# A change to a kernel

A Trainium2 kernel in raw Bass. Each change is traced through the code before it is run; then its result is given, and at the end why.

## The inputs

From the reference program:

~~~python
D_MODEL = 1024
BATCH = 1
SEQ = 512
DEPTH = 2
RET_HEADS = 4
RET_DK = 128
RET_DV = 128
RET_CHUNK = 128
ROPE_BASE = 10000.0
GDN_HEADS = 4
GDN_DK = 128
GDN_DV = 128
GDN_CHUNK = 64
SHORT_CONV = 4
RET_WIDTH = RET_HEADS * RET_DV
GDN_WIDTH = GDN_HEADS * GDN_DV
MIX0_OUT = RET_WIDTH + GDN_WIDTH
MIX0_SPLITS = (RET_HEADS * RET_DK, RET_HEADS * RET_DK, RET_WIDTH, RET_WIDTH,
               GDN_HEADS * GDN_DK, GDN_HEADS * GDN_DK, GDN_WIDTH, GDN_WIDTH,
               GDN_HEADS, GDN_HEADS)
MIX0_IN = sum(MIX0_SPLITS)
D_RNN = D_MODEL
LRU_BLOCKS = 8
LRU_BLOCK = D_RNN // LRU_BLOCKS
LRU_CONV = 4
LRU_C = 8.0
D_FF = ((8 * D_MODEL // 3 + 127) // 128) * 128
FFN_CONV = 3
EPS = 1e-6
N_EVEN = (DEPTH + 1) // 2
N_ODD = DEPTH // 2
HEAD_DIM = 64
SB_HEADS = 8
SWA_HEADS = 8
SWA_KV_HEADS = 2
WINDOW = 128
BLOCK = 128
D_FF_2 = 4 * D_MODEL
ROPE_THETA = 10000.0
NORM_EPS = 1e-6
N_BRANCHES = 2
SB_WIDTH = SB_HEADS * HEAD_DIM
SWA_Q_WIDTH = SWA_HEADS * HEAD_DIM
def setup_inputs(seed=0):
    out = dict(first_inputs(seed))
    for name, value in second_inputs(seed + 1).items():
        if name != "x":
            out[name + "_2"] = value
    return out
def setup_inputs(seed=0):
    import zlib
    import numpy as np
    out = dict(_drawn_inputs(seed))
    spreads = {}
    factors = {'gdn_out_gain': 4.845,
     'lru_b_a': 8.0,
     'lru_b_x': 8.0,
     'ffn_conv_b': 4.536,
     'mix_norm_g_2': 4.674,
     'q_norm_g_2': 8.0,
     'k_norm_g_2': 8.0,
     'sinks_2': 8.0}
    for name, (base, spread) in spreads.items():
        noise = np.random.default_rng([zlib.crc32(name.encode()), seed]).standard_normal(out[name].shape)
        drawn = base * np.exp(spread * noise) if base else spread * noise
        out[name] = __import__('jax').numpy.asarray(drawn.astype(out[name].dtype))
    for name, factor in factors.items():
        out[name] = (out[name] * factor).astype(out[name].dtype)
    return out
~~~

## The kernel

This version passes the check below. Parts that the changes do not touch are left out, as marked.

~~~python
import numpy as np
import concourse.bass as bass
import concourse.mybir as mybir
F32 = mybir.dt.float32
F32R = mybir.dt.float32r
BF16 = mybir.dt.bfloat16
ALU = mybir.AluOpType
ACT = mybir.ActivationFunctionType
AX = mybir.AxisListType
P = 128
T = 512
D = 1024
KT = D // P
TC = T // P
HEADS = 4
DK = 128
FF_TILES = 22
LRU_TILES = 8
LAYERS2 = 2
MLP_GROUPS = 4
EPS = 1e-6
NEG = -1e30
LEVELS = 7
RAW = 4
SPLIT = 3
AHEAD = 2
FIRST_SPLITS = (0, 1, 4)
KEPT_GATES = 4
X_PARTS = 8
UW = KT * P
PARTS = KT // 2
FF_GROUPS = [(0, 8), (8, 8), (16, 6)]
KEY_AT = [0, T, 2 * T - P, 3 * T - 3 * P]
KEYS = 4 * T - 6 * P
LRU_ORDER = [("lru_x", m) for m in range(6)] + [("lru_ax", 0), ("lru_x", 6), ("lru_x", 7)]
LRU_ORDER += [("lru_gate", 0), ("lru_gate", 1), ("lru_ax", 1)] + [("lru_gate", m) for m in range(2, LRU_TILES)]
def vector_layout():
    cols, at = {}, 0
    for name, n in (("norm_mix", 2 * KT), ("norm_ffn", 2 * KT), ("norm_final", KT),
                    ("gdn_conv", 4 * 12), ("gdn_gain", 1), ("a_log", HEADS), ("dt_bias", HEADS),
                    ("lru_conv", 4 * 8), ("lru_conv_b", 8), ("lru_b_a", 8), ("lru_b_x", 8),
                    ("lru_lambda", 8), ("ffn_conv", 2 * 3 * 44), ("ffn_conv_b", 2 * 44),
                    ("mix_norm2", 3 * KT), ("mlp_norm2", 2 * KT), ("q_gain2", 2), ("k_gain2", 2),
                    ("sinks2", 2 * 8)):
        cols[name] = at
        at += n
    return cols, at
VEC, NVEC = vector_layout()
CONST_W = (("ident", P), ("ones", P), ("halves", P), ("tri_le", P),
           ("levels", LEVELS * P), ("sb_mask", P), ("swa_mask", 3 * P), ("cos128", T), ("sin128", T),
           ("cos64", T), ("sin64", T), ("ret_decay", HEADS * T))
CON, NCON = {}, 0
for _n, _w in CONST_W:
    CON[_n] = (NCON, _w)
    NCON += _w
# ... lines 56 to 66 stand in the diff
    def ffn(layer):
        out = []
        for first, n in FF_GROUPS:
            out += [("up", layer, i, j) for i in range(first, first + n) for j in range(2)]
            out += [("down", layer, first, m) for m in range(KT)]
        return out
    units += ffn(0)
    units += LRU_ORDER
    units += [("lru_out", m) for m in range(KT)]
    units += ffn(1)
    for layer in range(LAYERS2):
        units += [("kv", layer, n) for n in range(2)]
        units += [("pair", layer, 0, n) for n in range(3)]
        units += beside_pairs(layer)
        units += [("merge", layer, m, n) for m in range(KT) for n in range(2 if m < KEPT_GATES else 0, 3)]
        units += [("out2", layer, m) for m in range(KT)]
        for g in range(MLP_GROUPS):
            units += [("mlp_up", layer, g, i) for i in range(KT)]
            units += [("mlp_down", layer, g, m) for m in range(KT)]
    return units
ORDER = unit_order()
UNIT = {name: n for n, name in enumerate(ORDER)}
N_UNITS = len(ORDER)
def unit_bank(name):
    kind, *at = name
    if kind == "ba":
        return 2
    if kind == "mix" and at[0] == 0:
        return (0, 1, 4)[at[1] % 3]
    if kind in ("mix", "merge", "pair", "kv"):
        return at[-1] % 2
    return (2 * at[1] + at[2] if kind == "up" else at[-1]) % 4
EARLY_Y, LATE_Y = (0, 1, 4, 5, 2, 6), (3, 7)
MIX_OUT_BLOCKS = [(m, kk) for m in range(KT) for kk in EARLY_Y] + [(m, kk) for m in range(KT) for kk in LATE_Y]
LATE_BANK = (0, 1, 5, 6, 2, 3, 4, 7)
BANK = {name: unit_bank(name) for name in ORDER}
for _layer in range(LAYERS2):
    for _n in range(3):
        BANK["pair", _layer, 0, _n] = (3, 4, 1)[_n]
    for _n, _name in enumerate(beside_pairs(_layer)):
        BANK[_name] = _n % 2
class Done:
    def __init__(self, sem, plan):
        self.sem, self.plan, self.n = sem, plan, 0
    def mark(self, *event):
        self.n += 1
        self.plan[event] = self.n
        return self.sem, 1
    def at(self, *event):
        return self.sem, self.plan.get(event, 1)
# ... lines 117 to 121 left out
    def mark(self):
        return self.sem, 1
    def at(self, u):
        return self.sem, u + 1
class Arena:
    def __init__(self, nc, name, base):
        self.nc, self.name, self.at = nc, name, base
    def take(self, name, shape, dt=F32):
        size = int(np.prod(shape[1:])) * (2 if dt == BF16 else 4)
        t = self.nc.alloc_sbuf_tensor_at(f"{name}_{self.name}", shape, dt, offset=self.at)
        self.at += -(-size // 32) * 32
        return t
class Kernel:
    def __init__(self, nc, plans, wstream, w_vec, w_con, xT, out):
        self.nc = nc
        self.wstream, self.w_vec, self.w_con, self.xT, self.out = wstream, w_vec, w_con, xT, out
        self.pe_done = Done(nc.alloc_semaphore("pe_done"), plans.setdefault("pe", {}))
        self.act_done = Done(nc.alloc_semaphore("act_done"), plans.setdefault("act", {}))
# ... lines 140 to 173 left out
        self.scale = sbuf("scale", [P, T])
        self.base = arena.at
        self.lru_g = Arena(nc, "k", gates_at).take("lru_g", [P, KT, T])
        self.bank = [nc.alloc_psum_tensor(f"bank{b}", [P, T], F32) for b in range(8)]
        self.ident, self.ones, self.halves = (self.con[:, CON[n][0]:CON[n][0] + P] for n in ("ident", "ones", "halves"))
    def vcol(self, name, i=0, n=1):
        at = VEC[name] + i
        return self.vec[:, at:at + n]
    def const(self, name):
        at, w = CON[name]
        return self.w_con[:, at:at + w]
def mixer_memory(k):
    take = Arena(k.nc, "mix", k.base).take
# ... lines 187 to 193 left out
    k.land_r = [take(f"land_r{j}", [P, T]) for j in range(4)]
    k.mq, k.mk, k.mv = [[take(f"{n}{j}", [P, T]) for j in range(2)] for n in ("q", "k", "v")]
    k.vt_r = take("vt_r", [P, TC, P])
    k.pj = take("pj", [P, KEYS])
    k.mg, k.mrot, k.k_sq = [take(n, [P, T]) for n in ("g", "rot", "k_sq")]
    k.q_sq = k.sq2[:, 1, :]
    k.taps = [take("tap", [P, T])[:], k.pj[:, 0:T], k.pj[:, T:2 * T]]
    k.dec, k.decb, k.expg = [take(n, [P, T]) for n in ("dec", "decb", "expg")]
    k.um, k.xs, k.inv, k.invT = [take(n, [P, T]) for n in ("um", "xs", "inv", "invT")]
    k.kb, k.kt = [take(n, [P, T]) for n in ("kb", "kt")]
    k.state, k.vnew = take("state", [P, P]), take("vnew", [P, P])
    k.mix_lands = [k.mpad[1][:, 3:], k.mpad[0][:, 3:], k.mpad[2][:, 3:], k.gate_d[:]]
    k.mix_lands += [k.land_r[n][:] for n in (2, 0, 1, 3)]
def ffn_memory(k, arena):
    return ([arena.take(f"fpad{j}", [P, T + 2]) for j in range(2)], [arena.take(f"cv{j}", [P, T]) for j in range(2)])
def lru_memory(k):
    take = Arena(k.nc, "lru", k.base).take
    k.lpad = [take(f"pad{j}", [P, T + 3]) for j in range(2)]
    k.xr, k.rr, k.aa = take("xr", [P, LRU_TILES, T]), take("rr", [P, LRU_TILES, T]), take("aa", [P, LRU_TILES, T])
    k.aa2, k.th = take("aa2", [P, 2, T]), take("th", [P, 2, T])
    k.ii = take("ii", [P, 2, T])
    k.c8, k.half_b = take("c8", [P, 3, LRU_TILES]), take("half_b", [P, 2, LRU_TILES])
def attention_memory(k):
    arena = Arena(k.nc, "att", k.base)
    take = arena.take
    k.kept, k.zeros = take("kept", [P, 2, T + 8]), take("zeros", [P, 8])
    k.id_b, k.mask_b = take("id_b", [P, P], BF16), take("mask_b", [P, 4 * P], BF16)
    k.cos64, k.sin64 = take("cos", [P, T]), take("sin", [P, T])
    k.both_gains = take("both_gains", [P, KT])
    k.gates = take("gates", [P, KEPT_GATES, 2, T])
    shared = arena.at
    k.ffn_mem[1] = ffn_memory(k, arena)
    k.ssum2, k.masks = take("ssum2", [P, T]), take("masks", [P, 4 * P])
    arena.at = shared
    k.lands = [take(n, [P, T]) for n in ("land_q", "land_k", "land_v", "land_w")]
    k.aq = take("q", [P, T])
    k.vt = take("vt", [P, TC, P])
    k.stick_w, k.keep = take("stick_w", [P, 2, T]), take("keep", [P, 2, T])
    k.stick_wT = take("stick_wT", [P, 2, T])
    k.wq, k.wo = [take(n, [P, T]) for n in ("wq", "wo")]
    k.wk = k.wq
# ... lines 235 to 241 stand in the diff
    k.zk, k.zwk = take("zk", [P, 2, T]), take("zwk", [P, 2, T])
    arena.at = shared
    k.rel = take("rel", [P, 2, T])
def memory(k):
    k.ffn_mem = {0: ffn_memory(k, Arena(k.nc, "ffn", k.base))}
    mixer_memory(k)
    lru_memory(k)
    attention_memory(k)
class Fill:
    def __init__(self, units, piece):
        self.units, self.piece, self.at = list(units), piece, 0
    def part(self, n=1):
        for _ in range(n):
            if self.at < PARTS * len(self.units):
                n_unit, at = divmod(self.at, PARTS)
                self.piece(n_unit, self.units[n_unit], at)
                self.at += 1
    def rest(self):
        self.part(PARTS * len(self.units) - self.at)
CONV_ORDER = (1, 0, 2)
def head_shares(hd):
    return (3, 2, 2, 2, 1) if hd + 1 < HEADS else (2, 1, 1, 1, 1)
def interleave(*tasks):
    order = sorted((first + (last - first) * (i + 1) / n, j)
                   for j, (_, n, first, last) in enumerate(tasks) for i in range(n))
    for _, j in order:
        next(tasks[j][0], None)
    for steps, *_ in tasks:
        assert next(steps, None) is None
STICK_ORDER = [(half, i) for half in range(2) for i in reversed(range(TC))]
TILES = len(STICK_ORDER)
ALL_TILES = PAIRS * TILES
STICK_LAG = 3
STICK_SLOTS = 3 * (ALL_TILES + STICK_LAG)
PAIR_SLOTS = 3 * TILES
HALF_AT = (10, 22)
WINDOW_SLOTS = PAIR_SLOTS * (PAIRS - 1) + HALF_AT[1] + 12
def filling(fill, parts):
    for _ in range(parts - 1):
        fill.part()
        yield
    fill.part()
def layer_tasks(stick, window, fill):
    return ((stick, STICK_SLOTS, 0, STICK_SLOTS / WINDOW_SLOTS), (window, WINDOW_SLOTS, 0, 1),
            (filling(fill, len(fill.units) * PARTS), len(fill.units) * PARTS, 0, 1))
def window_slots():
    for t in range(WINDOW_SLOTS):
        yield [(m, t - PAIR_SLOTS * m) for m in range(PAIRS)]
def ret_scores(k, j):
    b, at = ((2, 0), (3, 0), (5, 0), (5, 2 * P))[j]
    return k.bank[b][:, at:at + T - j * P]
def seen_keys(i):
    return (i + 1) * P
def z_view(k, n, i):
    return k.bank[2 + n % 2][:, 0:seen_keys(i)]
def wq_sums(k):
    return k.bank[3][:, T - 2 * TC:T].rearrange("p (n h) -> p n h", n=TC)
def score_view(k, n):
    return k.bank[6 + n // 2][:, (n % 2) * 2 * P:(n % 2) * 2 * P + 2 * P]
def ch(x, c):
    return x[:, c * P:c * P + P]
def head_rows(half):
    return slice(half * 64, half * 64 + 64), slice(64 - half * 64, 128 - half * 64)
def by_tile(x):
    return x[:].rearrange("p (c i) -> p c i", c=TC)
def pe_program(k):
    pe, bank = k.nc.tensor, k.bank
    act_done, dve_done, unit_done, lo_done = k.act_done, k.dve_done, k.unit_done, k.lo_done
    mark = k.pe_done.mark
    emptied = {}
    def product(dst, slot, b, rh, rl, start, stop):
        wh = k.w_hi[:, slot, b * P:b * P + P]
        wl = k.w_lo[:, slot, b * P:b * P + P]
        pe.matmul(dst, wh, rh, start=start, stop=False)
        pe.matmul(dst, wh, rl, start=False, stop=False)
        return pe.matmul(dst, wl, rh, start=False, stop=stop)
    def blocks(u, b, ks, xh, xl, K, made=None):
        if ks[0] == 0:
            pe.wait_ge(*lo_done.at(u))
            if b in emptied:
                by, event = emptied[b]
                pe.wait_ge(*by.at(*event))
        for kk in ks:
            if made:
                pe.wait_ge(*dve_done.at(*made(kk)))
            mm = product(bank[b][:], u % SPLIT, kk, xh[:, kk, :], xl[:, kk, :], kk == 0, kk == K - 1)
        if ks[-1] == K - 1:
            mm.then_inc(*unit_done.mark())
    def project(name, xh, xl, event, K=KT):
        u = UNIT[name]
        blocks(u, BANK[name], range(K), xh, xl, K)
        emptied[BANK[name]] = (dve_done, (event, u))
    def wave(names, xh, xl, event, made, K=KT, between=None):
        for n, name in enumerate(names[:AHEAD]):
            blocks(UNIT[name], BANK[name], range(K - 1), xh, xl, K, made if n == 0 else None)
        if between:
            between()
        for n, name in enumerate(names[:AHEAD]):
            blocks(UNIT[name], BANK[name], [K - 1], xh, xl, K, made if n == 0 else None)
            emptied[BANK[name]] = (dve_done, (event, UNIT[name]))
        for name in names[AHEAD:]:
            project(name, xh, xl, event, K)
# ... lines 344 to 576 left out
    pe.wait_ge(*act_done.at("scale", "lru"))
# ... lines 578 to 601 left out
    def stick(layer):
        def values(pair):
            pe.wait_ge(*dve_done.at("fill", UNIT["pair", layer, pair, 2]))
            if pair > 0:
                pe.wait_ge(*act_done.at("stick_wT", layer, pair * TILES - 1))
            for c in range(TC):
                mm = pe.transpose(ch(bank[4], c), ch(k.lands[2], c), k.ident)
            mm.then_inc(*mark("v_t", layer, pair))
        def logits(g):
            half, i = STICK_ORDER[g % TILES]
            if g % TILES == 0:
                pe.wait_ge(*dve_done.at("qk", layer, g // TILES))
            if g >= 2:
                pe.wait_ge(*act_done.at("stick_keep", layer, g - 2))
            z = z_view(k, g, i)
            pe.matmul(z, ch(k.aq, i), k.zk[:, half, 0:seen_keys(i)], start=True, stop=False)
            pe.matmul(ch(z, i), k.id_b[:], k.mask_b[:, 0:P], start=False, stop=True).then_inc(*mark("z", layer, g))
        def turned(g):
            pe.wait_ge(*k.pool_done.at("stick_w", layer, g))
            pe.wait_ge(*(act_done.at("stick_wT", layer, g - 1) if g % TILES else act_done.at("vt", layer, g // TILES)))
            for s in range(STICK_ORDER[g % TILES][1] + 1):
                mm = pe.transpose(ch(bank[4], s), ch(k.stick_w[:, g % 2], s), k.ident)
            mm.then_inc(*mark("stick_wT", layer, g))
        def output(g):
            half, i = STICK_ORDER[g % TILES]
            r = slice(half * 64, half * 64 + 64)
            if g % TILES == 0 and g > 0:
                pe.wait_ge(*dve_done.at("att_y", layer, g // TILES - 1))
            pe.wait_ge(*act_done.at("stick_wT", layer, g))
            for s in range(i + 1):
                mm = pe.matmul(bank[5][r, i * P:i * P + P], k.vt[:, s, r], ch(k.stick_wT[:, g % 2], s), start=s == 0,
                               stop=s == i)
            mm.then_inc(*mark("att_o", layer, g))
        for g in range(ALL_TILES + STICK_LAG):
            if g >= 3:
                output(g - 3)
            if g >= 2 and (g - 2) % TILES == 0 and g - 2 < ALL_TILES:
                values((g - 2) // TILES)
            yield
            if 2 <= g < ALL_TILES + 2:
                turned(g - 2)
            yield
            if g < ALL_TILES:
                logits(g)
            yield
    def window(layer):
        def sums(m):
            pe.wait_ge(*act_done.at("wq_sq", layer, m))
            for n in range(TC):
                mm = pe.matmul(wq_sums(k)[:, n, :], ch(k.sq, n), k.halves[:, 0:P:64], start=True, stop=True)
            mm.then_inc(*mark("wq_sum", layer, m))
        def scores(m, half):
            if half == 0:
                pe.wait_ge(*dve_done.at("wq", layer, m))
            if half == 1 or m > 0:
                pe.wait_ge(*act_done.at("wo", layer, m - 1 + half, 1 - half))
            for n in range(TC):
                s = score_view(k, n)
                if n == 0:
                    pe.matmul(s[:, 0:P], k.id_b[:], k.mask_b[:, P:2 * P], start=True, stop=True)
                    pe.matmul(s[:, P:2 * P], k.id_b[:], k.mask_b[:, 3 * P:4 * P], start=True, stop=False)
                    mm = pe.matmul(s[:, P:2 * P], k.wq[:, 0:P], k.zwk[:, half, 0:P], start=False, stop=True)
                else:
                    pe.matmul(s, k.id_b[:], k.mask_b[:, 2 * P:4 * P], start=True, stop=False)
                    mm = pe.matmul(s, k.wq[:, n * P:n * P + P], k.zwk[:, half, (n - 1) * P:(n + 1) * P],
                                   start=False, stop=True)
            mm.then_inc(*mark("scores", layer, m, half))
        def turned(m, half):
            pe.wait_ge(*dve_done.at("probs", layer, m, half))
            for n in range(TC):
                for s in range(2):
                    to = ((n % 2) * 2 + s) * P
                    mm = pe.transpose(bank[6 + n // 2][:, to:to + P], k.p_t[:, n, s * P:s * P + P], k.ident)
            mm.then_inc(*mark("pT", layer, m, half))
        def output(m, half):
            r = slice(half * 64, half * 64 + 64)
            pe.wait_ge(*act_done.at("pT", layer, m, half))
            seen = k.pT[:].rearrange("p n s -> p (n s)")
            for n in range(TC):
                to = min((n + 2) * P, T)
                mm = pe.matmul(bank[6][r, n * P:to], k.wvt[:, n, r], seen[:, (2 * n + 1) * P:(n + 1) * P + to],
                               start=n == 0, stop=n == 3, skip_group_check=True)
# ... lines 684 to 695 stand in the diff
            yield
    def attention(layer):
        stage = ("att", 1) if layer == 1 else "final"
        wave([("kv", layer, n) for n in range(2)], k.x_hi, k.x_lo, "fill", x_made(stage),
             between=(lambda: sum_squares(bank[7][:], k.ssum, stage)) if layer == 1 else final_sums)
        first = Fill([("pair", layer, 0, n) for n in range(3)], fill_piece)
        first.part(4)
        pe.wait_ge(*dve_done.at("fill", UNIT["kv", layer, 1]))
        if layer == 1:
            pe.wait_ge(*act_done.at("scale", ("att", 1)))
        for c in range(TC):
            mm = pe.transpose(ch(bank[7], c), ch(k.wo, c), k.ident)
        mm.then_inc(*mark("wv_t", layer))
        pe.wait_ge(*act_done.at("wk_sq", layer))
        pe.matmul(bank[6][:], k.halves, k.sq, start=True, stop=True).then_inc(*mark("wk_sum", layer))
        first.rest()
        interleave(*layer_tasks(stick(layer), window(layer), Fill(beside_pairs(layer), fill_piece)))
    def merge(layer):
        for m in range(KT):
            j = m % 2
            for gate in range(2 if m >= KEPT_GATES else 0):
                project(("merge", layer, m, gate), k.x_hi, k.x_lo, "gate")
            u = UNIT["merge", layer, m, 2]
            pe.wait_ge(*lo_done.at(u))
            if m >= 2:
                pe.wait_ge(*dve_done.at("merged", layer, m - 2))
            for b in range(KT):
                if m == 0:
                    pe.wait_ge(*dve_done.at("att_y", layer, b))
                mm = product(bank[2 + 2 * j + b // 4][:], u % SPLIT, b, k.y_hi[:, b, :], k.y_lo[:, b, :],
                             b % 4 == 0, b % 4 == 3)
            mm.then_inc(*unit_done.mark())
    for layer in range(LAYERS2):
        attention(layer)
        merge(layer)
        for b in (2, 3):
            emptied[b] = (dve_done, ("merged", layer, KT - 2))
        wave([("out2", layer, m) for m in range(KT)], k.m_hi, k.m_lo, "added", lambda kk: ("merged_lo", layer, kk))
        for g in range(MLP_GROUPS):
            ups = [("mlp_up", layer, g, i) for i in range(KT)]
            if g == 0:
# ... lines 737 to 743 left out
def act_program(k):
    act, bank, vcol = k.nc.scalar, k.bank, k.vcol
    pe_done, act_done, dve_done, unit_done = k.pe_done, k.act_done, k.dve_done, k.unit_done
    hi_done, mark, now = k.hi_done, act_done.mark, act_done.now
    def w_split():
# ... lines 749 to 754 left out
        act.activation(k.w_hi[:, u % SPLIT, :], k.raw[:, u % RAW, :], ACT.Copy).then_inc(*hi_done.mark())
# ... lines 756 to 760 left out
    def inverse_root(dst, src, scale, *event):
        act.activation(dst, src, ACT.Ln, scale=scale, bias=k.eps_col[:]).then_inc(*mark())
        act.wait_ge(*now())
        act.activation(dst, dst, ACT.Exp, scale=-0.5).then_inc(*mark(*event))
    def norm(stage):
        ln_exp_tables()
        act.wait_ge(*pe_done.at("norm", stage))
        inverse_root(k.scale[:], bank[7][:], 1.0 / D, "scale", stage)
    def summing(stage):
        return k.pool_done if stage == ("ffn", 0) else dve_done
    def next_x(stage, m, gain, both_gains=False):
        act.activation(k.x_hi[:, m, :], k.h[:, m, :], ACT.Copy, scale=gain).then_inc(*mark("x_hi", stage, m))
# ... lines 773 to 775 left out
        if both_gains:
            if m >= 2:
                act.wait_ge(*dve_done.at("ssum2", stage, m - 1))
            act.activation(k.rstd[:] if m > 0 else k.ssum2[:], k.h[:, m, :], ACT.Square,
                           scale=vcol("norm_final", m)).then_inc(*mark("h_sq2", stage, m))
    def down(units, stage=None, gain=None, gain_at=0, both_gains=False):
# ... lines 782 to 806 left out
    def taps(hd, j):
# ... lines 808 to 813 left out
        act.activation(dst[:], k.mpad[j][:, 3:], ACT.Copy, scale=vcol("gdn_conv", w0 + 3)).then_inc(*mark())
        for s in range(3):
            act.activation(k.taps[s], k.mpad[j][:, s:s + T], ACT.Copy,
                           scale=vcol("gdn_conv", w0 + s)).then_inc(*mark("taps", hd, j))
# ... lines 818 to 830 left out
    act.activation(k.t8[1][:], k.t8[1][:], ACT.Exp, scale=-1.0).then_inc(*mark())
    act.wait_ge(*now())
    act.activation(k.t8[1][:], k.t8[1][:], ACT.Ln, bias=1.0).then_inc(*mark())
    act.activation(k.neg_a[:], vcol("a_log", 0, HEADS), ACT.Exp).then_inc(*mark("neg_a"))
# ... lines 835 to 837 left out
    act.activation(k.col["egl"][:], bank[7][:, 0:HEADS * TC].rearrange("p (h c) -> p h c", h=HEADS),
                   ACT.Exp).then_inc(*mark())
    act.activation(k.col["kscale"][:], k.col["gc"][:], ACT.Exp).then_inc(*mark())
    act.activation(k.col["tail"][:], k.col["tail"][:], ACT.Exp).then_inc(*mark("tail"))
# ... lines 842 to 849 left out
    def norm_root(hd, which):
        dst, b = (k.k_sq[:], 7) if which == "k" else (k.q_sq, 5 if hd > 0 else 3)
        act.wait_ge(*pe_done.at(which + "_sum", hd))
        inverse_root(dst, bank[b][:], 1.0, which + "_root", hd)
# ... lines 854 to 860 left out
    def mixer_head(hd, fill):
# ... lines 862 to 864 left out
        at = CON["ret_decay"][0] + hd * T
        act.dma_start(k.decay[:], k.w_con[:, at:at + T]).then_inc(k.decay_loaded, 16)
        act.wait_ge(*dve_done.at("dec_log", hd))
        act.activation(k.dec[:], k.dec[:], ACT.Exp).then_inc(*mark("dec", hd))
        act.activation(k.expg[:], bank[5][:], ACT.Exp).then_inc(*mark("expg", hd))
        fill.part(share[0])
        act.wait_ge(*dve_done.at("fill", UNIT["mix", hd, 7]))
        act.activation(k.mg[:], k.gate_d[:], ACT.Silu).then_inc(*mark("gate", hd))
        act.activation(k.land_r[3][:], k.land_r[3][:], ACT.Silu).then_inc(*mark("gate_r", hd))
        act.wait_ge(*pe_done.at("vr_t", hd))
        act.activation(k.vt_r[:], by_tile(bank[2]), ACT.Copy).then_inc(*mark("vr_t", hd))
        fill.part(share[1])
        fill.part(share[2])
        for lev in range(1, LEVELS):
            act.wait_ge(*pe_done.at("xs", hd, lev))
            act.activation(k.xs[:], bank[4][:], ACT.Copy).then_inc(*mark("xs", hd, lev))
# ... lines 881 to 891 left out
        act.activation(k.mv[hd % 2][:], bank[4][:], ACT.Copy).then_inc(*mark("us", hd))
        act.activation(k.mk[hd % 2][:], bank[5][:], ACT.Copy).then_inc(*mark("wt", hd))
        for c in range(TC):
            fill.part()
            if c == 0:
# ... lines 897 to 900 left out
                act.activation(k.mrot[:], bank[2][:], ACT.Copy).then_inc(*mark("ret", hd))
            if c == 1:
                act.wait_ge(*pe_done.at("ret_sum", hd))
                inverse_root(k.rstd[:], bank[3][:], 1.0 / DK, "ret_root", hd)
# ... lines 905 to 909 left out
        inverse_root(k.rstd[:], bank[2][:], 1.0 / DK, "o_root", hd)
        act.activation(k.y_hi[:, hd, :], k.mrot[:], ACT.Copy).then_inc(*mark("mix_y", hd))
        act.wait_ge(*dve_done.at("o", hd))
        act.activation(k.y_hi[:, hd + HEADS, :], k.mv[hd % 2][:], ACT.Copy).then_inc(*mark("mix_y", hd + HEADS))
# ... lines 914 to 923 left out
    def conv_ffn(layer, next_stage, next_gain, next_at):
        norm(("ffn", layer))
        pad, cv = k.ffn_mem[layer]
        for first, n in FF_GROUPS:
            for i in range(first, first + n):
                for j in range(2):
# ... lines 930 to 935 left out
                    act.activation(cv[j][:], pad[j][:, 2:], ACT.Identity, scale=vcol("ffn_conv", m * 3 + layer * 132 + 2),
# ... lines 937 to 941 left out
                act.activation(k.y_hi[:, i - first, :], cv[1][:], ACT.Copy).then_inc(*mark("ffn_y", layer, i))
# ... lines 943 to 948 left out
    act.activation(k.c8[:, 0, :], k.c8[:, 0, :], ACT.Exp, scale=-1.0).then_inc(*mark())
# ... lines 950 to 954 left out
    def lru_tap(m):
        act.wait_ge(*dve_done.at("pad", UNIT["lru_x", m]))
        act.activation(k.xr[:, m, :], k.lpad[m % 2][:, 3:], ACT.Identity, scale=vcol("lru_conv", m * 4 + 3),
                       bias=vcol("lru_conv_b", m)).then_inc(*mark("lru_tap", m))
    def lru_x_hi(m):
        act.wait_ge(*dve_done.at("lru_conv", m))
        act.activation(k.y_hi[:, m, :], k.xr[:, m, :], ACT.Copy).then_inc(*mark("lru_xr", m))
    def lru_ri(half, four):
        for n in range(4 * four, 4 * four + 4):
# ... lines 964 to 968 left out
            if n % 2 == 0:
                act.activation(k.rr[:, m, :], bank[4 + n % 4][:], ACT.Tanh, scale=0.5,
                               bias=k.half_b[:, 0, m:m + 1]).then_inc(*mark("lru_ri", half * 8 + n))
            else:
                if m >= 2:
                    act.wait_ge(*dve_done.at("lru_ix", m - 2))
                act.activation(k.ii[:, m % 2, :], bank[4 + n % 4][:], ACT.Tanh, scale=0.5,
# ... lines 976 to 978 left out
    def lru_decay(m):
# ... lines 980 to 982 left out
        act.activation(k.aa[:, m, :], k.rr[:, m, :], ACT.Exp, scale=k.c8[:, 1, m:m + 1],
# ... lines 984 to 986 left out
        act.activation(k.aa2[:, j, :], k.rr[:, m, :], ACT.Exp, scale=k.c8[:, 2, m:m + 1],
                       bias=k.c8[:, 2, m:m + 1]).then_inc(*mark())
        act.activation(k.th[:, j, :], k.rr[:, m, :], ACT.Tanh, scale=k.c8[:, 0, m:m + 1],
                       bias=k.c8[:, 0, m:m + 1]).then_inc(*mark("lru_tanh", m))
    def lru_sqrt(half):
        for m in range(half * 4, half * 4 + 4, 2):
            act.wait_ge(*dve_done.at("lru_root", m + 1))
            both = k.rr[:, m:m + 2, :]
            act.activation(both, both, ACT.Sqrt, scale=0.25).then_inc(*mark("lru_sqrt", m))
# ... lines 996 to 1002 left out
    def lru_y(m):
        act.wait_ge(*dve_done.at("lru_out", m))
        act.activation(k.y_hi[:, m, :], k.xr[:, m, :], ACT.Copy).then_inc(*mark("lru_y", m))
# ... lines 1006 to 1059 left out
    act.wait_ge(*dve_done.at("both_gains"))
    conv_ffn(1, "final", "norm_final", 0)
    ln_exp_tables()
    act.wait_ge(*pe_done.at("norm", "final"))
    inverse_root(k.rstd[:], bank[7][:], 1.0 / D, "rstd", "final")
    act.wait_ge(*dve_done.at("scale_sq"))
    inverse_root(k.scale[:], k.scale[:], 1.0 / D, "scale", "final")
    def stick(layer):
        sigmoid_tables()
        for g in range(ALL_TILES + STICK_LAG):
            if g >= 2 and (g - 2) % TILES == 0:
                pair = (g - 2) // TILES
                if pair > 0:
                    act.wait_ge(*pe_done.at("att_o", layer, g - 3))
                if pair < PAIRS:
                    act.wait_ge(*pe_done.at("v_t", layer, pair))
                    act.activation(k.vt[:], by_tile(bank[4]), ACT.Copy).then_inc(*mark("vt", layer, pair))
                if pair > 0:
                    act.activation(k.y_hi[:, pair - 1, :], bank[5][:], ACT.Copy).then_inc(*mark("att_y", layer, pair - 1))
            yield
            if 2 <= g < ALL_TILES + 2:
                seen = seen_keys(STICK_ORDER[(g - 2) % TILES][1])
                act.wait_ge(*pe_done.at("stick_wT", layer, g - 2))
                if g >= 4:
                    act.wait_ge(*pe_done.at("att_o", layer, g - 4))
                act.activation(k.stick_wT[:, g % 2, 0:seen], bank[4][:, 0:seen],
                               ACT.Copy).then_inc(*mark("stick_wT", layer, g - 2))
            yield
            if g < ALL_TILES:
                half, i = STICK_ORDER[g % TILES]
                act.wait_ge(*pe_done.at("z", layer, g))
                if g >= 2:
                    act.wait_ge(*pe_done.at("stick_wT", layer, g - 2))
                z = z_view(k, g, i)
                act.activation(k.keep[:, g % 2, 0:seen_keys(i)], z, ACT.Sigmoid, scale=-1.0).then_inc(*mark())
                act.activation(k.stick_w[:, g % 2, 0:seen_keys(i)], z,
                               ACT.Sigmoid).then_inc(*mark("stick_keep", layer, g))
            yield
    def window(layer):
        def squares(m):
            act.wait_ge(*dve_done.at("fill", UNIT["pair", layer, m, 3]))
            act.activation(k.sq, k.lands[3][:], ACT.Square).then_inc(*mark("wq_sq", layer, m))
# ... lines 1102 to 1125 stand in the diff
                                           ACT.Copy).then_inc(*mark("pT", layer, m, half))
                    if at == HALF_AT[half] + 9:
                        r = slice(half * 64, half * 64 + 64)
                        act.wait_ge(*pe_done.at("wo", layer, m, half))
                        act.activation(k.wo[r, :], bank[6][r, :], ACT.Copy).then_inc(*mark("wo", layer, m, half))
                if at == HALF_AT[1] + 10:
                    act.wait_ge(*act_done.at("wo", layer, m, 1))
                    act.activation(k.y_hi[:, m + 4, :], k.wo[:], ACT.Copy).then_inc(*mark("att_y", layer, m + 4))
            yield
    def attention(layer):
        for n in range(2):
            act.wait_ge(*unit_done.at(UNIT["kv", layer, n]))
            w_split()
        first = Fill([("pair", layer, 0, n) for n in range(3)], fill_piece)
        act.wait_ge(*dve_done.at("fill", UNIT["kv", layer, 1]))
        act.activation(k.sq, k.wk[:], ACT.Square).then_inc(*mark("wk_sq", layer))
        act.wait_ge(*pe_done.at("wv_t", layer))
        act.activation(k.wvt[:], by_tile(bank[7]), ACT.Copy).then_inc(*mark("wvt", layer))
        first.part(4)
        act.wait_ge(*pe_done.at("wk_sum", layer))
        if layer == 0:
            act.wait_ge(*dve_done.at("h_final"))
        inverse_root(k.rstd[:], bank[6][:], 1.0 / 64, "wk_root", layer)
        first.rest()
        interleave(*layer_tasks(stick(layer), window(layer), Fill(beside_pairs(layer), fill_piece)))
    def merge(layer):
        for m in range(KT):
            j = m % 2
            g = k.gates[:, m] if m < KEPT_GATES else k.g_t[:, j]
            for gate in range(2):
                u = UNIT["merge", layer, m, gate]
                if m >= KEPT_GATES:
                    act.wait_ge(*unit_done.at(u))
                    w_split()
                act.wait_ge(*dve_done.at("gate" if m >= KEPT_GATES else "fill", u))
                act.activation(g[:, gate, :], g[:, gate, :], ACT.Sigmoid).then_inc(*mark("gates", layer, m, gate))
            act.wait_ge(*unit_done.at(UNIT["merge", layer, m, 2]))
            w_split()
            act.wait_ge(*dve_done.at("merged", layer, m))
            act.activation(k.m_hi[:, m, :], g[:, 0, :], ACT.Copy).then_inc(*mark("merged_hi", layer, m))
    for layer in range(LAYERS2):
        attention(layer)
        merge(layer)
        down([("out2", layer, m) for m in range(KT)], ("mlp", layer), "mlp_norm2", layer * KT)
        norm(("mlp", layer))
        for g in range(MLP_GROUPS):
            for i in range(KT):
# ... lines 1173 to 1178 left out
                act.activation(k.y_hi[:, i, :], k.rel[:, j, :], ACT.Copy).then_inc(*mark("mlp_y", layer, g, i))
# ... lines 1180 to 1188 left out
def dve_program(k):
    dve, bank, vcol = k.nc.vector, k.bank, k.vcol
    pe_done, act_done, dve_done, unit_done = k.pe_done, k.act_done, k.dve_done, k.unit_done
    mark, now = dve_done.mark, dve_done.now
# ... lines 1193 to 1212 left out
    def norm(stage):
        dve.wait_ge(*act_done.at("scale", stage))
    def scaled(dst, src, *event):
        return dve.tensor_tensor(dst, src, k.scale[:], ALU.mult).then_inc(*mark(*event))
    def down(units, stage=None, gain=None, gain_at=0, both_gains=False):
# ... lines 1218 to 1237 left out
    def fill_piece(n, name, at):
# ... lines 1239 to 1243 left out
        if hd > 0 and n == 3:
            dve.wait_ge(*act_done.at("gate", hd - 1))
# ... lines 1246 to 1547 left out
    for half in range(2):
# ... lines 1549 to 1558 left out
    dve.tensor_tensor(k.scale[:], k.rstd[:], k.rstd[:], ALU.mult).then_inc(*mark())
    dve.wait_ge(*now())
    dve.tensor_tensor(k.scale[:], k.scale[:], bank[6][:], ALU.mult).then_inc(*mark("scale_sq"))
    dve.wait_ge(*act_done.at("scale", "final"))
    dve.tensor_tensor(k.scale[:], k.scale[:], k.rstd[:], ALU.mult).then_inc(*mark("scale_final"))
# ... lines 1564 to 1568 left out
    def queries_and_keys(layer, pair):
        at = (layer, pair)
        dve.wait_ge(*dve_done.at("fill", UNIT["pair", layer, pair, 1]))
        dve.tensor_copy(k.aq[:], k.lands[0][:]).then_inc(*mark())
        for half in range(2):
# ... lines 1574 to 1576 left out
    def stick(layer):
        for g in range(ALL_TILES + STICK_LAG):
# ... lines 1579 to 1590 left out
            if g > 2 and (g - 2) % TILES == 0:
                pair = (g - 2) // TILES - 1
                dve.wait_ge(*act_done.at("att_y", layer, pair))
                dve.tensor_tensor(k.y_lo[:, pair, :], bank[5][:], k.y_hi[:, pair, :].bitcast(F32),
                                  ALU.subtract).then_inc(*mark("att_y", layer, pair))
            yield
            yield
    def rope(dst, rot, *event):
        for a in range(0, P, 64):
            lo, hi = slice(a, a + 32), slice(a + 32, a + 64)
            dve.wait_ge(*now())
            dve.tensor_tensor(rot[lo, :], dst[hi, :], k.sin64[hi, :], ALU.mult).then_inc(*mark())
            dve.wait_ge(*now())
            dve.tensor_tensor(rot[hi, :], dst[lo, :], k.sin64[lo, :], ALU.mult).then_inc(*mark())
            yield
        dve.wait_ge(*now())
        dve.tensor_tensor(dst[:], dst[:], k.cos64[:], ALU.mult).then_inc(*mark())
        dve.wait_ge(*now())
        dve.tensor_tensor(dst[:], dst[:], rot[:], ALU.add).then_inc(*mark(*event))
        yield
    def window(layer):
        def keys():
            dve.wait_ge(*act_done.at("wk_root", layer))
            dve.wait_ge(*now())
            dve.scalar_tensor_tensor(k.wk[:], k.wk[:], vcol("k_gain2", layer), k.rstd[:], ALU.mult,
                                     ALU.mult).then_inc(*mark())
            yield
            yield from rope(k.wk, k.rot)
            dve.wait_ge(*now())
            for half in range(2):
                r, other = head_rows(half)
                mm = dve.tensor_scalar(k.zwk[r, half, :], k.wk[r, :], 0.125, None, ALU.mult)
                mm.then_inc(*(mark("wk", layer) if half else mark()))
            yield
        def queries(m):
            dve.wait_ge(*now())
            dve.tensor_scalar(k.wq[:], k.lands[3][:], vcol("q_gain2", layer), None, ALU.mult).then_inc(*mark())
            yield from rope(k.wq, k.rot, "wq", layer, m)
        def maxima(half):
            for b in range(2):
                dve.tensor_reduce(k.st[:, 0, 2 * b:2 * b + 2], bank[6 + b][:].rearrange("p (n s) -> p n s", n=2),
# ... lines 1632 to 1638 stand in the diff
        def probabilities(m, half):
            dve.wait_ge(*act_done.at("exps", layer, m, half))
            dve.tensor_tensor(k.st[:, 4, :], k.st[:, 2, :], k.st[:, 3, :], ALU.add).then_inc(*mark())
            dve.wait_ge(*now())
            dve.reciprocal(k.st[:, 4, :], k.st[:, 4, :]).then_inc(*mark())
            dve.wait_ge(*now())
            for n in range(TC):
                dve.tensor_scalar(k.p_t[:, n, :], k.p_t[:, n, :], k.st[:, 4, n:n + 1], None,
                                  ALU.mult).then_inc(*mark("probs", layer, m, half))
        turning = keys()
        for slot in window_slots():
            for m, at in slot:
                if at == HALF_AT[0] - 4:
                    turning = queries(m)
                for half in range(2):
# ... lines 1654 to 1664 stand in the diff
                    dve.tensor_tensor(k.y_lo[:, m + 4, :], k.wo[:], k.y_hi[:, m + 4, :].bitcast(F32),
                                      ALU.subtract).then_inc(*mark("att_y", layer, m + 4))
            next(turning, None)
            yield
    def attention(layer):
        def fill_piece(n, name, at):
            if at < PARTS - 1:
                return
            u = UNIT[name]
            if name[0] == "merge":
                dst, factor = k.gates[:, name[2], name[3], :], 1.0
            elif name[0] == "kv":
                dst, factor = (k.wk, k.wo)[name[2]], 1.0
            else:
                dst, factor = k.lands[name[3]], 0.125 if name[3] == 0 else 1.0
                if name[2] > 0 and name[3] == 2:
                    dve.wait_ge(*pe_done.at("v_t", layer, name[2] - 1))
            dve.wait_ge(*unit_done.at(u))
            dve.scalar_tensor_tensor(dst if name[0] == "merge" else dst[:], bank[BANK[name]][:], factor, k.scale[:], ALU.mult,
                                     ALU.mult).then_inc(*mark("fill", u))
            w_low()
        first = Fill([("kv", layer, n) for n in range(2)] + [("pair", layer, 0, n) for n in range(3)], fill_piece)
        first.part(8)
        if layer == 0:
            h_final(range(KT))
        first.part(8)
        queries_and_keys(layer, 0)
        first.rest()
        interleave(*layer_tasks(stick(layer), window(layer), Fill(beside_pairs(layer), fill_piece)))
    def merge(layer):
        for m in range(KT):
            j = m % 2
            g = k.gates[:, m] if m < KEPT_GATES else k.g_t[:, j]
            for gate in range(2 if m >= KEPT_GATES else 0):
                u = UNIT["merge", layer, m, gate]
                dve.wait_ge(*unit_done.at(u))
                scaled(g[:, gate, :], bank[BANK["merge", layer, m, gate]][:], "gate", u)
                w_low()
            dve.wait_ge(*act_done.at("gates", layer, m, 1))
            dve.wait_ge(*unit_done.at(UNIT["merge", layer, m, 2]))
            for gate in range(2):
                dve.tensor_tensor(g[:, gate, :], g[:, gate, :], bank[2 + 2 * j + gate][:], ALU.mult).then_inc(*mark())
# ... lines 1707 to 1712 left out
    for layer in range(LAYERS2):
        attention(layer)
        merge(layer)
        down([("out2", layer, m) for m in range(KT)], ("mlp", layer), "mlp_norm2", layer * KT)
        norm(("mlp", layer))
        for g in range(MLP_GROUPS):
            for i in range(KT):
                u, j = UNIT["mlp_up", layer, g, i], i % 2
                dve.wait_ge(*unit_done.at(u))
                dve.scalar_tensor_tensor(k.rel[:, j, :], bank[i % 4][:], 0.0, k.scale[:], ALU.max,
# ... lines 1723 to 1753 left out
    pool, pe_done, dve_done, mark, now = k.nc.gpsimd, k.pe_done, k.dve_done, k.pool_done.mark, k.pool_done.now
# ... lines 1755 to 1786 left out
    for layer in range(LAYERS2):
# ... lines 1788 to 1810 left out
def unit_arrays(a):
    units = {}
# ... lines 1813 to 1822 left out
    for layer in range(2):
# ... lines 1824 to 1833 left out
    for half in range(2):
# ... lines 1835 to 1839 left out
    for layer in range(LAYERS2):
        w_in = a["w_in_2"][layer]
        w = column_blocks(np.concatenate([w_in[:, :1536], w_in[:, 1536:2048][:, order], w_in[:, 2048:]], axis=1))
        both = column_blocks(np.concatenate([a["w_branch_sb_2"][layer], a["w_branch_swa_2"][layer][order]], axis=0))
        for n in range(2):
            units["kv", layer, n] = w[16 + n]
        for m in range(4):
            for n in range(4):
                units["pair", layer, m, n] = w[4 * n + m]
        for m in range(KT):
            for n, x in enumerate((w[18 + m], w[26 + m], both[m])):
                units["merge", layer, m, n] = x
# ... lines 1852 to 1861 left out
    units = unit_arrays(a)
# ... lines 1863 to 1933 left out
~~~

## The check

Each version is built for the chip and then run in the instruction-level simulator with its race detector on. The run must end, and the outputs must be finite and agree with the reference within bounds. A version can fail by a data race, a semaphore race, a deadlock, NaN or inf, wrong values, a read of memory that it has not written, or a refusal by the build. The simulator fills memory that was never written with NaN and refuses most reads of bytes that still belong to an earlier tile.

## Change 1, to the kernel above

~~~diff
--- before.py
+++ after.py
@@ -56,11 +56,10 @@
 NSMALL = 3 * P
 PAIRS = 4
 def beside_pairs(layer):
-    units = [("pair", layer, 0, 3)]
-    units += [("pair", layer, pair, n) for pair in (1, 2) for n in range(4)]
-    units += [("merge", layer, 0, 0)]
-    units += [("pair", layer, 3, n) for n in range(4)]
-    return units + [("merge", layer, m, gate) for m in range(KEPT_GATES) for gate in range(2)][1:]
+    merges = [("merge", layer, m, gate) for m in range(KEPT_GATES) for gate in range(2)]
+    units = [("pair", layer, 0, 3)] + [("pair", layer, 1, n) for n in (3, 0, 1, 2)]
+    units += [("pair", layer, 2, n) for n in (0, 3, 1, 2)] + merges[:1]
+    return units + [("pair", layer, 3, n) for n in (0, 3, 1, 2)] + merges[1:]
 def unit_order():
     units = [("ba",)] + [("mix", hd, n) for hd in range(HEADS) for n in range(8)]
     units += [("mix_out", n) for n in range(KT)]
@@ -235,7 +234,7 @@
     k.rot = Arena(k.nc, "att", k.ssum_at).take("rot", [P, T])
     k.wvt = take("wvt", [P, TC, P])
     k.p_t, k.pT = take("p_t", [P, TC, 2 * P]), take("pT", [P, TC, 2 * P])
-    k.st, k.rq = take("st", [P, 5, TC]), take("rq", [P, TC, 2])
+    k.st, k.rq = take("st", [P, 5, TC]), take("rq", [P, 2, TC, 2])
     arena.at = shared
     k.g_t = take("g_t", [P, 2, 2, T])
     k.m_hi, k.m_lo = take("m_hi", [P, KT, T], F32R), take("m_lo", [P, KT, T], F32R)
@@ -684,12 +683,12 @@
             mm.then_inc(*mark("wo", layer, m, half))
         for slot in window_slots():
             for m, at in slot:
-                if at == HALF_AT[0] - 1:
+                if at == (HALF_AT[0] - 1 if m == 0 else HALF_AT[1] - 3 - PAIR_SLOTS):
                     sums(m)
                 for half in range(2):
                     if at == HALF_AT[half]:
                         scores(m, half)
-                    if at == HALF_AT[half] + 7:
+                    if at == HALF_AT[half] + 6:
                         turned(m, half)
                     if at == HALF_AT[half] + 9:
                         output(m, half)
@@ -1102,24 +1101,27 @@
         def exps(m, half):
             act.wait_ge(*dve_done.at("max", layer, m, half))
             for n in range(TC):
-                act.activation(k.p_t[:, n, :], score_view(k, n), ACT.Exp, scale=k.rq[:, n, half:half + 1],
+                act.activation(k.p_t[:, n, :], score_view(k, n), ACT.Exp, scale=k.rq[:, m % 2, n, half:half + 1],
                                bias=k.st[:, 1, n:n + 1], accum_out=k.st[:, 2, n:n + 1]).then_inc(*mark())
             act.activation(k.st[:, 3, :], k.st[:, 1, :], ACT.Exp,
                            bias=vcol("sinks2", layer * 8 + m + half * 4)).then_inc(*mark("exps", layer, m, half))
+        def root(m):
+            act.wait_ge(*pe_done.at("wq_sum", layer, m))
+            inverse_root(k.rq[:, m % 2], wq_sums(k), 1.0 / 64, "wq_root", layer, m)
         for slot in window_slots():
             for m, at in slot:
-                if at == HALF_AT[0] - 3:
+                if at == (HALF_AT[0] - 3 if m == 0 else HALF_AT[1] - 6 - PAIR_SLOTS):
                     squares(m)
                 for half in range(2):
-                    if at == HALF_AT[half] + 2:
+                    if at == HALF_AT[half] + 1:
                         ln_exp_tables()
-                        if half == 0:
-                            act.wait_ge(*pe_done.at("wq_sum", layer, m))
-                            inverse_root(k.rq[:], wq_sums(k), 1.0 / 64, "wq_root", layer, m)
-                    if at == HALF_AT[half] + 3:
+                        if m == 0 and half == 0:
+                            root(0)
+                        if half == 1 and m + 1 < PAIRS:
+                            root(m + 1)
                         exps(m, half)
                         sigmoid_tables()
-                    if at == HALF_AT[half] + 7:
+                    if at == HALF_AT[half] + 6:
                         act.wait_ge(*pe_done.at("pT", layer, m, half))
                         for b in range(2):
                             act.activation(k.pT[:, 2 * b:2 * b + 2, :], bank[6 + b][:].rearrange("p (n s) -> p n s", n=2),
@@ -1632,7 +1634,7 @@
                                   AX.X, ALU.max).then_inc(*mark())
         def offsets(m, half):
             dve.wait_ge(*now())
-            dve.tensor_tensor(k.st[:, 0, :], k.st[:, 0, :], k.rq[:, :, half], ALU.mult).then_inc(*mark())
+            dve.tensor_tensor(k.st[:, 0, :], k.st[:, 0, :], k.rq[:, m % 2, :, half], ALU.mult).then_inc(*mark())
             dve.wait_ge(*now())
             dve.tensor_scalar(k.st[:, 1, :], k.st[:, 0, :], vcol("sinks2", layer * 8 + m + half * 4), -1.0, ALU.max,
                               ALU.mult).then_inc(*mark("max", layer, m, half))
@@ -1654,11 +1656,10 @@
                     if at == HALF_AT[half] + 1:
                         dve.wait_ge(*pe_done.at("scores", layer, m, half))
                         maxima(half)
-                    if at == HALF_AT[half] + (1 if half else 3):
                         if half == 0:
                             dve.wait_ge(*act_done.at("wq_root", layer, m))
                         offsets(m, half)
-                    if at == HALF_AT[half] + 5:
+                    if at == HALF_AT[half] + 3:
                         probabilities(m, half)
                 if at == HALF_AT[1] + 11:
                     dve.wait_ge(*act_done.at("att_y", layer, m + 4))
~~~

### Trace

1. Hunks in order.
 - `beside_pairs`: new unit order. u0 is (0,3); u1 to u4 are (1,3),(1,0),(1,1),(1,2); u5 to u8 are (2,0),(2,3),(2,1),(2,2); u9 is merge(0,0); u10 to u13 are (3,0),(3,3),(3,1),(3,2); u14 to u20 are merges.
 - `k.rq` becomes [P,2,TC,2].
 - PE: `sums(m)` for m>0 moves to at = 22-3-24 = -5; `turned` moves from +7 to +6.
 - ACT: `squares(m)` for m>0 moves to at = -8; `root(m+1)` runs in the half-1 slot of m; `exps` moves to +1; the pT copy to +6.
 - DVE: `offsets` of half 0 joins the maxima at +1; `probabilities` moves to +3.
 - Shared places touched: `lands[3]`, `k.sq`, bank 3 columns 504 to 511 (`wq_sums`), `rq`, `st`, `p_t`, `pT`, banks 6 and 7.

2. Schedule numbers. PAIR_SLOTS = 24, WINDOW_SLOTS = 72+22+12 = 106, and STICK_SLOTS = 105, scaled so that stick and window slots share positions. The 21 units make 84 parts, so unit u ends at slot position 5.05(u+1). The (1,3) fill falls at 10.1, (2,3) at 35.3 and (3,3) at 60.6. A window slot t sits at t+1. ORDER and the bank table both come from `beside_pairs`, so weights and banks stay in step.

3. Does the (1,3) fill overwrite `lands[3]` before its readers finish? `queries(0)` reads it at DVE slot 6, earlier in the same queue, and `rope`'s `dve.wait_ge(*now())` right behind that read covers it before this fill. `squares(0)` reads it at ACT slot 7, and DVE's wait on `wq_root` comes only at slot 11, after this fill. However PE runs `sums(0)` at slot 9, position 10, behind `pe.wait_ge(*act_done.at("wq_sq", layer, m))`. Only then does it issue the last part of u1, at 10.1, and the fill waits on that unit's `unit_done`. The chain closes it.
 For pair 2, queries(1) is at slot 30, sums(1) at 19 and the fill at 35.3. For pair 3, queries(2) is at 54, sums(2) at 43 and the fill at 60.6. Both are ordered by the same chain.

4. Are `lands[3]` and `sq` ready for the earlier squares? squares(1), (2), (3) run at slots 16, 40, 64, after fills at 10.1, 35.3, 60.6, each awaited through `dve_done.at("fill", UNIT["pair", layer, m, 3])`. The old `sq` was read by sums(0) at 9; ACT waited on `wq_sum` 0 in `root(0)` at slot 11. root(1) at 23 and root(2) at 47 do the same for the later ones.

5. `rq`: root(m+1) writes the half last read by pair m-1. ACT issued exps(m-1,1) earlier, behind "max", so DVE's read is over. In-queue completion before the overwrite is covered because DVE's "probs" waits on "exps", and ACT later waits on "pT" behind those. exps(m+1,0) waits on "max", behind DVE's wait on `wq_root`. `k.rq[:, m % 2, :, half]` is [P,4], and the scale operand is [P,1]. Both are legal; growth is 32 bytes.

6. Half pipeline: scores +0, max and offsets +1, exps +1, probs +3, turned and pT +6, output and wo +9. At m=0 half 0, ACT issues `root(0)` before `exps`, and DVE needs root only after its maxima. No cycle appears. `turned` waits on probs, behind exps, so the score banks have been read before transposes overwrite them. exps(m,1) overwrites `p_t` at 23, after ACT's wait on PE's "pT" at 16.

7. The other landings: (1,1) now ends at 20.2, (2,1) at 40.4, (3,1) at 65.6. The DVE stick lines that call `queries_and_keys` for later pairs are left out. PE reads the old `aq` in logits(7), slot 23, so those calls belong at about slots 24, 48, 72, after the fills. Values land at 25.2, 45.4, 70.7, before PE slots 30, 54, 78.

8. Bank 3 is shared: `z_view` uses bank 2 + n%2, so odd g uses bank 3, while `wq_sums` takes its last 8 columns. Odd tiles have i = 2 or 0, at most 384 columns, so bytes never overlap. The bank does. The Trainium skill's PSUM page states that two engines in one bank and quadrant at once collide even at disjoint columns, and that a guard must be by bank.

9. Old placement for pair 0, which remains: z and its sigmoids for g run at slot 3g+2. keep(1) is at ACT slot 5, squares(0) at 7, sums(0) at PE slot 9, z(3) at 11. The `wq_sq` wait covers keep(1), because it is later on `act_done`. So sums(0) is guarded by bank.

10. New placement for pair 1: ACT slot 16 does stick_wT(3), the pT copy of (0,0), then squares(1). ACT slot 17 does keep(5): two Sigmoids reading `z_view(k, 5, 2)`, bank 3 columns 0 to 383. PE slot 17 writes z(5); PE slot 19 writes sums(1) into bank 3. What makes sums(1) wait for keep(5)? Its own wait is `wq_sq` 1, an ACT event of slot 16, before keep(5).

11. Other PE waits between z(5) and sums(1), position 18 to 20:
 - Slot 18, output(3): `stick_wT` 3, ACT slot 16.
 - Slot 19, stick turned(4): pool `stick_w` 4 and `stick_wT` 3. Tile 4's sigmoids were at ACT slot 14. The pool's lines are left out, but tile 4 has no need of tile 5.
 - Slot 19, window m=0 goes first: output(0,0) waits on act "pT" (0,0), ACT slot 16.
 - Fill: u3 began at about 16.4, before z(5); u4 begins at about 21.5. No new unit wait falls between.
 - PE's next wait that covers keep(5) is logits(7), `stick_keep` 5, at slot 23, too late.
 So PE's write of bank 3 and ACT's reads of bank 3 are unordered. They can well meet in time: finishing squares(1) releases sums(1), and the next ACT instructions are keep(5)'s Sigmoids.

12. Later trips repeat this: squares(2) at 40, keep(13) at 41, sums(2) at 43; squares(3) at 64, keep(21) at 65, sums(3) at 67. The reverse direction holds: root(1) reads bank 3 at ACT slot 23 after keep(7), and z(9) at PE slot 29 follows turned(7), whose `stick_wT` 6 is ACT slot 25.

13. Weighing: landings, `rq` and the shortened softmax chain are ordered. The one open place is bank 3, where the earlier `sums(m)` lost its cover against the odd tile's Sigmoids. The columns are disjoint, so values would survive a byte-level view; a check by bank should report a PSUM conflict first. The forecast is a data race, with the remaining doubt on whether the detector works by bank.

Verdict before the run: it fails with a data race (chance of passing: 27 in 100).

### Result

The version failed with a data race.

~~~text
PsumBankConflict: PSUM bank conflict (core 0): PE WRITE(bank3) and the earlier Activation READ(bank3) both use PSUM bank 3, partitions 0-31, and nothing orders them: the earlier instruction is Activation instruction #790 and engine PE is only synchronized with Activation instructions through #788.
Prior Instruction I-16740 : ACT Activation out=[dt.float32@stick_w_att_145_set+512:[[1024, 128], [1, 384]]] in=[dt.float32@bank3_set:[[512, 128], [1, 384]], 0, 1, 0] func=ActivationFunctionType.Sigmoid  update:S[act_done]++1
Current Instruction I-7815 :  PE Matmult wait:S[act_done]>=561 out=[dt.float32@bank3_set+504:[[512, 128], [1, 2]]] in=[dt.float32@con_k_59_set+256:[[384, 128], [64, 2]], dt.float32@sq_k_60_set:[[1024, 128], [1, 128]]] start_tensor_calc=True stop_tensor_calc=True tile_size=(128, 128) tile_position=(0, 0) 
~~~

## Trying a fix

Step 10 found it: the Sigmoid #790 into `stick_w` is the odd tile's second read of bank 3, while `sums(m)` waits for 561, the square, reaching only #788. `sums(m)` needs `stick_keep` of tile 8m-3 for m = 1, 2, 3: tiles 5, 13, 21.

~~~diff
--- before.py
+++ after.py
@@ -647,4 +647,6 @@
         def sums(m):
             pe.wait_ge(*act_done.at("wq_sq", layer, m))
+            if m > 0:
+                pe.wait_ge(*act_done.at("stick_keep", layer, m * TILES - 3))
             for n in range(TC):
                 mm = pe.matmul(wq_sums(k)[:, n, :], ch(k.sq, n), k.halves[:, 0:P:64], start=True, stop=True)
~~~

The event follows both Sigmoids of the last odd tile whose logits PE issued before the sums, so the bank is free. Those logits precede the wait by two slots, and ACT needs nothing from PE after it, so no deadlock appears. The remaining risk is root(m+1) sharing its slot with the odd tile's logits: stick positions tie with window positions and sort first, so ACT awaits z before root. Left-out lines leave some doubt. Chance of passing: 85 in 100.

The patched version passed the check.

The pass bears out the wait on `stick_keep`; it does not show separately that pairs 2 and 3 would have failed, and the patched version was not run on a chip. The patch cures the fault: it adds only the missing order. It gives up the overlap of `sums(m)` with that odd tile's Sigmoids. Moving `squares(m)` for m > 0 to ACT slot 18, 42 and 66 should mend it too, as its `wq_sq` would then follow them; that was not run.

## Why change 1 failed

In the original kernel `squares(1)` ran at ACT slot 31, after tile 9's Sigmoids at 29, and `sums(1)` at PE slot 33, before z(11) at 35. Its wait on `wq_sq` thus covered the odd tile by queue order alone.

The rule is the Trainium skill's PSUM page: two engines on one bank and quadrant must be ordered, even at disjoint columns. The page measured TensorE writes against ScalarE reads raising `PSUM_COLLISION` with wrong data, so an overlap on a chip would harm. The failing version was not run on a chip either.

The trace in hindsight. The forecast before the first run was right, and steps 10 and 11 decided it.

Step 11 has one false claim: "PE's next wait that covers keep(5) is logits(7)". Stick `output(4)` at PE slot 21 waits on `stick_wT` 4, marked at ACT slot 19, after keep(5) at 17; `scores(0, 1)` at 22 also waits on "wo" from ACT slot 19. Both come after `sums(1)` at 19, so the finding stands.

Step 7's slots for `queries_and_keys` and step 11's pool remark rest on left-out lines. The first result settles step 13's doubt: the detector refuses disjoint columns of one bank. The patched version guards all three trips of steps 10 and 12, and its pass agrees with step 12 on the reverse direction, `root(m+1)` against the odd tiles' logits.

To carry over. When a PSUM access is moved, recheck which accesses by other engines to the same bank and quadrants its semaphore waits still cover; disjoint columns do not help, by the Trainium skill's PSUM page.
